# A change to a kernel

A Trainium2 kernel in Tile. Each change is traced through the code before it is run; then its result is given, and at the end why.

## The inputs

From the reference program:

~~~python
D_MODEL = 1024
BATCH = 1
SEQ = 512
DEPTH = 2
MEM_LEN = 256
D_FF = 2816
FFN_RES = 0.5
EPS = 1e-6
MIX_W = D_MODEL
CONV_W = D_MODEL // 4
CONV_LEN = 3
HG_HEAD_DIM = 64
HG_W = 3 * D_MODEL // 8
HG_HEADS = HG_W // HG_HEAD_DIM
HG_EXP_CLIP = 80.0
RW_HEAD_DIM = 64
RW_W = MIX_W - CONV_W - HG_W
RW_HEADS = RW_W // RW_HEAD_DIM
RW_DECAY_RANK = 64
RW_A_RANK = 64
RW_G_RANK = 128
RW_PROJ = 3 * RW_W + RW_DECAY_RANK + RW_A_RANK + RW_G_RANK
RW_SPLITS = (RW_W, 2 * RW_W, 3 * RW_W, 3 * RW_W + RW_DECAY_RANK, 3 * RW_W + RW_DECAY_RANK + RW_A_RANK)
RW_DECAY_SCALE = 0.606531
RW_GN_EPS = 64e-5
CONV_PROJ = 3 * CONV_W
HG_PROJ = 4 * HG_W
IN_W = CONV_PROJ + HG_PROJ + RW_PROJ
CHUNK = 64
XA_HEADS = 4
XA_HEAD_DIM = D_MODEL // XA_HEADS
DEPTH_2 = 1
A_HEADS = 4
A_QK_DIM = 64
A_V_DIM = 2 * A_QK_DIM
B_HEADS = 4
B_HEAD_DIM = 64
DILATED_PATTERNS = ((128, 1), (512, 4), (2048, 16))
DILATED_BLK = 128
C_HEADS = 4
C_HEAD_DIM = 64
IDX_HEADS = 8
IDX_DIM = 64
TOPK_MAX = 256
def setup_inputs(seed=0):
    out = dict(first_inputs(seed))
    for name, value in second_inputs(seed + 1).items():
        if name != "x":
            out[name + "_2"] = value
    return out
def setup_inputs(seed=0):
    import zlib
    import numpy as np
    out = dict(_drawn_inputs(seed))
    spreads = {}
    factors = {'conv_b': 3.071,
     'hgrn_lb_logits': 6.726,
     'hgrn_norm': 4.168,
     'rwkv_k_k': 6.96,
     'rwkv_ln_w': 4.694,
     'xattn_norm': 8.0,
     'mem_norm': 7.561,
     'ffn2_norm': 3.686,
     'lam_q1_2': 5.905,
     'lam_k1_2': 5.002,
     'norm_mem_2': 5.256,
     'norm_memkv_2': 3.691,
     'conv_b_2': 11.724,
     'lam_q2_2': 3.824,
     'lam_k2_2': 3.001}
    for name, (base, spread) in spreads.items():
        noise = np.random.default_rng([zlib.crc32(name.encode()), seed]).standard_normal(out[name].shape)
        drawn = base * np.exp(spread * noise) if base else spread * noise
        out[name] = jnp.asarray(drawn.astype(out[name].dtype))
    for name, factor in factors.items():
        out[name] = (out[name] * factor).astype(out[name].dtype)
    return out
~~~

## The kernel

This version passes the check below. Parts that the changes do not touch are left out, as marked.

~~~python
import math
from contextlib import ExitStack
import numpy as np
import concourse.bass as bass
import concourse.tile as tile
from concourse import mybir
FT = mybir.dt.float32
FR = mybir.dt.float32r
I32 = mybir.dt.int32
AF = mybir.ActivationFunctionType
OP = mybir.AluOpType
AX = mybir.AxisListType
PSUM = bass.MemoryType.PSUM
DRAM = bass.MemoryType.DRAM
S = 512
D = 1024
KD = D // 128
# ... lines 18 to 37 left out
class Cols:
    def __init__(self):
        self.at, self.n = {}, 0
    def add(self, name, n):
        self.at[name] = self.n
        self.n += n
VEC = Cols()
for _l in range(2):
    for _n, _c in (("ffn1_norm", 8), ("mix_norm", 8), ("conv_w", 6), ("conv_b", 2), ("hgrn_norm", 3),
# ... lines 47 to 49 left out
        VEC.add((_n, _l), _c)
for _n, _c in (("final_norm", 8), ("norm_mix_2", 8), ("subln_2", 1), ("norm_mem_2", 8), ("norm_memkv_2", 8),
               ("norm_ffn_2", 8), ("conv_w_2", 132), ("conv_b_2", 44), ("norm_final_2", 8), ("lam", 4)):
    VEC.add((_n, 0), _c)
CST = Cols()
for _n, _c in (("ident", 128), ("ic", 64), ("ones", 1), ("blk2", 2), ("reset", 512), ("smask", 256),
               ("lmask", 384), ("lmaskT", 64), ("causal", 128)):
    CST.add(_n, _c)
def constants():
    p = np.arange(128)
    c = np.zeros((128, CST.n), np.float32)
    def put(name, a):
        c[:, CST.at[name]:CST.at[name] + a.shape[1]] = a
    s, t = (p % 64)[:, None], np.arange(64)[None, :]
    put("ident", np.eye(128))
    put("ic", s == t)
    put("ones", np.ones((128, 1)))
    put("blk2", (p // 64)[:, None] == np.arange(2)[None, :])
    put("reset", np.broadcast_to((np.arange(512) % 64 != 0)[None, :], (128, 512)))
    strict, incl = (s < t) * 1.0, (s <= t) * 1.0
    put("smask", np.concatenate([-strict, incl, -strict, incl], 1))
    def low(r, q, n):
        return ((r // (2 * n) == q // (2 * n)) & (r // n % 2 == 1) & (q // n % 2 == 0)) | (r == q)
    put("lmask", np.concatenate([low(s, t, n) for n in (1, 2, 4, 8, 16, 32)], 1))
    put("lmaskT", low(t, s, 1))
    put("causal", np.where(np.arange(128)[None, :] <= p[:, None], 0.0, NEG))
    hm = np.concatenate([(s // (2 * n) == t // (2 * n)) & (s // n % 2 == 0) & (t // n % 2 == 1)
                         for n in (32, 16, 8, 4, 2, 1)], 1).astype(np.int32)
    dist = 511 - np.arange(640)
    n = np.maximum(dist, 0)
    nf = np.maximum(n, 1).astype(np.float32)
    large = 16 + (np.log(nf / np.float32(16)).astype(np.float32) / np.float32(math.log(128.0))
                  * np.float32(16)).astype(np.int32)
    b = np.where(n < 16, n, np.minimum(large, 31))
    onehot = ((np.arange(32)[:, None] == b[None, :]) & (dist >= 0)[None, :]).astype(np.float32)
    cnt = (dist <= 128) * 1 + ((dist % 4 == 0) & (dist <= 512)) * 1 + (dist % 16 == 0) * 1
    add = np.zeros((12, 640), np.float32)
# ... lines 87 to 99 stand in the diff
    rawp = pool("raw", 3)
# ... lines 101 to 133 stand in the diff
    lmask = [C("lmask", 384)[:, 64 * i:64 * i + 64] for i in range(6)]
    lmaskT = C("lmaskT", 64)
# ... lines 136 to 153 stand in the diff
    def gemm(w, u, act, evict, n=512):
        nk = len(act)
        hi, lo = unit(w, u, nk)
        ps = GP()[:, :n]
        for k, (xh, xl) in enumerate(act):
            c = slice(128 * k, 128 * k + 128)
            P.matmul(ps, lhsT=hi[:, c], rhs=xh, start=(k == 0), stop=False)
            P.matmul(ps, lhsT=hi[:, c], rhs=xl, start=False, stop=False)
            P.matmul(ps, lhsT=lo[:, c], rhs=xh, start=False, stop=(k == nk - 1))
        evict(ps)
    def split(src):
        hi, lo = F(), F()
        A.activation(hi, src, AF.Copy)
        V.tensor_sub(lo, src, hi.bitcast(FT))
        return hi, lo
    def col_sums(src, rhs, w, ntb=4):
        ps = MP()
        for tb in range(ntb):
            P.matmul(ps[:, w * tb:w * tb + w], lhsT=src[:, 128 * tb:128 * tb + 128], rhs=rhs,
                     start=True, stop=True)
        return ps[:, :w * ntb]
    def rows(col, w, ntb=4):
        ps = MP()
        if w == 2:
            wide = T()
            V.tensor_copy(wide.rearrange("p (n e) -> p n e", n=8), bc(col[:, :, None], [128, 8, 64]))
            col = wide
        for tb in range(ntb):
            c = bc(col[:, tb:tb + 1], [128, 128]) if w == 1 else col[:, 128 * tb:128 * tb + 128]
            P.transpose(ps[:, 128 * tb:128 * tb + 128], c, ident)
        return ps[:, :128 * ntb]
    def rstd(ps, n, scale, eps):
        t = SM(n)
        A.activation(t, ps, AF.Sqrt, scale=scale, bias=eps)
        r = SM(n)
        V.reciprocal(r, t)
# ... lines 190 to 199 left out
    def norm_rows():
        return rows(rstd(col_sums(ssq[0], ones, 1), 4, 1.0 / D, epsc[:, 0:1]), 1)
    def norm(gain, l=0):
        rb = norm_rows()
        xs = []
        for j in range(KD):
            t = T()
            V.scalar_tensor_tensor(t, R[j], vc(gain, j, l), rb, op0=OP.mult, op1=OP.mult)
            xs.append(split(t))
        return xs
    for j in range(KD):
        add_sq(j, R[j])
    def add_res(j, ps, scale, last):
        V.scalar_tensor_tensor(R[j], ps, scale, R[j], op0=OP.mult, op1=OP.add)
        if last:
            add_sq(j, R[j])
    def ffn(xn, w_in, w_out, scale, act):
        for th, (k0, n) in enumerate(THIRDS):
            hs = []
            for f in range(k0, k0 + n):
                hs.append(act(f, xn, w_in))
            for j in range(KD):
                gemm(w_out[th], j, hs, lambda ps: add_res(j, ps, scale, th == 2))
    def swiglu(f, xn, w):
        box = {}
        def ev_gate(ps):
            box["g"] = T()
            A.activation(box["g"], ps, AF.Silu)
        def ev_up(ps):
            V.tensor_mul(box["g"], box["g"], ps)
            box["h"] = split(box["g"])
# ... lines 231 to 233 left out
    def conv_glu(f, xn, w):
        box = {}
        def conv(ps, i):
            t = T()
            A.activation(t, ps, AF.Identity, scale=vc("conv_w_2", 88 + i), bias=vc("conv_b_2", i))
            V.scalar_tensor_tensor(t[:, 1:], ps[:, :511], vc("conv_w_2", 44 + i), t[:, 1:], op0=OP.mult, op1=OP.add)
            V.scalar_tensor_tensor(t[:, 2:], ps[:, :510], vc("conv_w_2", i), t[:, 2:], op0=OP.mult, op1=OP.add)
            return t
        def ev_gate(ps):
            box["g"] = conv(ps, f)
            A.activation(box["g"], box["g"], AF.Silu)
        def ev_up(ps):
            t = conv(ps, 22 + f)
            V.tensor_mul(t, t, box["g"])
            box["h"] = split(t)
        gemm(w, 2 * f, xn, ev_gate)
        gemm(w, 2 * f + 1, xn, ev_up)
        return box["h"]
    def mem_kv(mem, gain, l, w):
# ... lines 253 to 259 stand in the diff
            else:
                q = T()
                A.activation(q, t, AF.Square)
                V.tensor_add(s, s, q)
        V.tensor_add(s[:, :256], s[:, :256], s[:, 256:])
        rb = rows(rstd(col_sums(s, ones, 1, 2), 2, 1.0 / D, epsc[:, 0:1]), 1, 2)
        act = []
        for j in range(4):
            t = T()
            for i in range(2):
                c = slice(256 * i, 256 * i + 256)
                V.scalar_tensor_tensor(t[:, c], raw[j][:, c], vc(gain, 2 * j + i, l), rb, op0=OP.mult, op1=OP.mult)
            hi, lo = split(t)
            act += [(hi[:, :256], lo[:, :256]), (hi[:, 256:], lo[:, 256:])]
        ks, vs = [], [[T(), T()], [T(), T()]]
        for j in range(8):
            if j % 2 == 0:
                ks.append(T())
            kd = ks[-1][:, 256 * (j % 2):256 * (j % 2) + 256]
            gemm(w, j, act, lambda ps: A.activation(kd, ps, AF.Copy, scale=1.0 / 16), 256)
        for j in range(8):
# ... lines 281 to 286 left out
            for m in range(2):
                P.transpose(pt[:, 128 * m:128 * m + 128], box["t"][:, 128 * m:128 * m + 128], ident)
# ... lines 289 to 291 left out
    def mem_attn(xn, kv, wq, wo, last=True):
        ks, vs = kv
        os = []
        for h in range(4):
# ... lines 296 to 303 left out
            for tb2 in range(2):
                ps = MP()
                p = T()
                mx = SM(2)
                sm = SM(2)
                rc = SM(2)
                for e in range(2):
                    tb = 2 * tb2 + e
                    for i in range(2):
                        P.matmul(ps[:, 256 * e:256 * e + 256], lhsT=q[i][:, 128 * tb:128 * tb + 128],
# ... lines 314 to 335 left out
        for j in range(KD):
            gemm(wo, j, os, lambda ps: add_res(j, ps, 1.0, last))
    def to_tok(src, dst=None, scale=1.0):
        ps = MP()
        for tb in range(4):
            P.transpose(ps[:, 128 * tb:128 * tb + 128], src(tb), ident)
        if dst is None:
            dst = T()
            A.activation(dst, ps, AF.Copy, scale=scale)
            return dst
        A.activation(dst, ps.rearrange("p (b e) -> p b e", b=4), AF.Copy, scale=scale)
    QUAD = [(hh, cp) for cp in range(2) for hh in range(2)]
    hs_ = lambda h: slice(64 * h, 64 * h + 64)
    def rwkv_pair(i, l, td, sg, r, k, v, wa2, g2):
        pw, pa, pg = MP(), MP(), MP()
        c = slice(128 * i, 128 * i + 128)
        P.matmul(pw, lhsT=wa2[0:64, c], rhs=td[0:64], start=True, stop=True)
        P.matmul(pa, lhsT=wa2[64:128, c], rhs=td[64:128], start=True, stop=True)
        P.matmul(pg, lhsT=g2[:, c], rhs=sg, start=True, stop=True)
        sw, a, g = T(), T(), T()
        A.activation(sw, pw, AF.Sigmoid, bias=vc("rwkv_w0", i, l))
        A.activation(a, pa, AF.Sigmoid, bias=vc("rwkv_a0", i, l))
        A.activation(g, pg, AF.Copy)
        cum = T()
        V.tensor_tensor_scan(cum, reset, sw, 0.0, OP.mult, OP.add)
        c3 = cum.rearrange("p (c t) -> p c t", c=8)
        mid, dl, gl, em = SM(), SM(), SM(), SM()
# ... lines 363 to 365 left out
        V.tensor_sub(c3, c3, bc(mid[:, :, None], [128, 8, 64]))
        A.activation(gl, dl, AF.Exp, scale=-DECAY)
        A.activation(em, mid, AF.Exp, scale=DECAY)
        ep, en = T(), cum
        A.activation(ep, cum, AF.Exp, scale=-DECAY)
        A.activation(en, cum, AF.Exp, scale=DECAY)
        kk = T()
        sq = T()
        A.activation(sq, k, AF.Square, scale=vc("rwkv_k_k", i, l))
        V.tensor_scalar(kk, k, vc("rwkv_k_k", i, l), None, op0=OP.mult)
        n2 = col_sums(sq, blk2, 2)
        nr = SM()
        A.activation(nr, n2, AF.Sqrt)
        V.tensor_scalar(nr, nr, 1e-12, None, op0=OP.max)
        ni = SM()
        V.reciprocal(ni, nr)
# ... lines 382 to 384 left out
        V.scalar_tensor_tensor(k, t, 1.0, k, op0=OP.add, op1=OP.mult)
        rk = t
        V.scalar_tensor_tensor(rk, r, vc("rwkv_r_k", i, l), k, op0=OP.mult, op1=OP.mult)
        bo = SM()
        A.activation(bo, col_sums(rk, blk2, 2), AF.Copy)
        bv = T()
        V.tensor_mul(bv, v, rows(bo, 2))
        b = a
        V.tensor_mul(b, kk, a)
# ... lines 394 to 400 stand in the diff
        V.tensor_mul(a3[:, :, 0], kk3[:, :, 0], em)
        V.tensor_mul(ar[:, 1], r, ep)
        blk = lambda x: (lambda tb: x[:, 128 * tb:128 * tb + 128])
        btok, ktok, vtok = to_tok(blk(b)), to_tok(blk(kt)), to_tok(blk(v))
        wa = [T(), T()]
        wa4 = [x.rearrange("p (b w e) -> p b w e", b=4, w=2) for x in wa]
        ps = MP()
        for tb in range(4):
            P.transpose(ps[:, 128 * tb:128 * tb + 128], ar[:, 0, 128 * tb:128 * tb + 128], ident)
        p4 = ps.rearrange("p (b h e) -> p b h e", b=4, h=2)
        for hh in range(2):
            A.activation(wa4[hh][:, :, 1, :], p4[:, :, hh, :], AF.Copy, scale=-1.0)
        sc = [[T(), T()] for _ in range(2)]
        for q in range(2):
            pq = [MP(), MP()]
            for e in range(2):
                tb = 2 * q + e
                for x, lt in ((0, b), (1, kt)):
                    for hh, cp in QUAD:
                        ch = 2 * tb + cp
                        P.matmul(pq[hh][hs_(cp), 256 * e + 128 * x:256 * e + 128 * x + 128],
                                 lhsT=lt[hs_(hh), 64 * ch:64 * ch + 64],
                                 rhs=ar[hs_(hh), :, 64 * ch:64 * ch + 64], start=True, stop=True)
            for hh in range(2):
                V.tensor_mul(sc[hh][q].rearrange("p (e w) -> p e w", e=2), pq[hh].rearrange("p (e w) -> p e w", e=2),
                             bc(smask[:, None, :], [128, 2, 256]))
# ... lines 427 to 430 left out
        for hh in range(2):
            for q in range(2):
                lt = sc[hh][q].rearrange("p (e w) -> p e w", e=2)[:, :, 0:64]
                G.tensor_add(lt, lt, bc(ic[:, None, :], [128, 2, 64]))
                o = 256 * hh + 128 * q
                V.tensor_mul(Z[:, o:o + 128].rearrange("p (e w) -> p e w", e=2), lt,
                             bc(lmaskT[:, None, :], [128, 2, 64]))
        PR = [(hh, tb) for hh in range(2) for tb in range(4)]
        pc = lambda hh, tb: slice(256 * hh + 64 * tb, 256 * hh + 64 * tb + 64)
        def mm8(lhs, rhs):
            ps = MP()
            for hh, tb in PR:
                for cp in range(2):
                    P.matmul(ps[hs_(cp), pc(hh, tb)], lhsT=lhs(hh, tb)[hs_(cp)], rhs=rhs(hh, tb)[hs_(cp)],
                             start=True, stop=True)
            return ps
        def masked(ps, n):
            x = T()
            V.tensor_mul(x.rearrange("p (b w) -> p b w", b=8), ps.rearrange("p (b w) -> p b w", b=8),
                         bc(lmask[n][:, None, :], [128, 8, 64]))
# ... lines 451 to 455 left out
        at = lambda x: (lambda hh, tb: x[:, pc(hh, tb)])
# ... lines 457 to 507 left out
        py = MP()
# ... lines 509 to 523 left out
        A.activation(mean, col_sums(Y, blk2, 2), AF.Copy, scale=1.0 / 64)
# ... lines 525 to 532 left out
    def hgrn_pair(i, l, q, f, gs, v, lb, omlb):
# ... lines 534 to 548 left out
        def scores(lt, rt, evict):
            pq = [MP(), MP()]
            for tb in range(4):
                for hh, cp in QUAD:
                    c = slice(128 * tb + 64 * cp, 128 * tb + 64 * cp + 64)
                    P.matmul(pq[hh][hs_(cp), 64 * tb:64 * tb + 64], lhsT=lt[hs_(hh), c], rhs=rt[hs_(hh), c],
# ... lines 555 to 558 left out
        scores(k, q, lambda o, p: V.tensor_mul(o, p, bc(ic[:, None, :], [128, 4, 64])))
        for n, h in enumerate((32, 16, 8, 4, 2, 1)):
# ... lines 561 to 564 left out
            V.tensor_sub(v4(e)[:, :, 1, :], v4(b)[:, :, 1, :], bc(ref, [128, nb, h]))
            G.tensor_sub(v4(e)[:, :, 0, :], bc(ref, [128, nb, h]), v4(b)[:, :, 0, :])
            A.activation(e, e, AF.Exp)
            V.tensor_mul(v4(e)[:, :, 1, :], v4(e)[:, :, 1, :], v4(q)[:, :, 1, :])
            V.tensor_mul(v4(e)[:, :, 0, :], v4(e)[:, :, 0, :], v4(k)[:, :, 0, :])
            m = hm[:, 64 * n:64 * n + 64]
            scores(e, e, lambda o, p: V.copy_predicated(o, bc(m[:, None, :], [128, 4, 64]), p))
        tk = lambda x, hh, tb: x[:, 128 * tb + 64 * hh:128 * tb + 64 * hh + 64]
        pn = [MP(), MP()]
        for tb in range(4):
            for hh in range(2):
                for cp in range(2):
                    P.matmul(pn[cp][hs_(hh), 128 * tb:128 * tb + 64], lhsT=tk(ktok, hh, tb)[hs_(cp)],
                             rhs=tk(vtok, hh, tb)[hs_(cp)], start=True, stop=True)
                    P.matmul(pn[cp][hs_(hh), 128 * tb + 64:128 * tb + 128], lhsT=tk(vtok, hh, tb)[hs_(cp)],
# ... lines 580 to 586 left out
        py = MP()
        zc = lambda n: (N if n == 1 else Zs)[:, 0 if n == 1 else 64 * n:64 if n == 1 else 64 * n + 64]
        for n in range(1, 8):
            for hh in range(2):
                P.matmul(py[hs_(hh), 64 * n:64 * n + 64], lhsT=zc(n)[hs_(hh)],
                         rhs=qi[hs_(hh), 64 * n:64 * n + 64], start=True, stop=True)
            if n < 7:
                V.scalar_tensor_tensor(zc(n + 1), zc(n), gl[:, n:n + 1], N[:, 64 * n:64 * n + 64],
                                       op0=OP.mult, op1=OP.add)
        V.tensor_add(o[:, 64:], o[:, 64:], py[:, 64:])
        sq = T()
        A.activation(sq, o, AF.Square)
        rb = rows(rstd(col_sums(sq, blk2, 2), 8, 1.0 / 64, epsc[:, 0:1]), 2)
        V.scalar_tensor_tensor(o, o, vc("hgrn_norm", i, l), rb, op0=OP.mult, op1=OP.mult)
# ... lines 601 to 610 stand in the diff
        def col(evict):
            gemm(w_in, u[0], xn, evict)
            u[0] += 1
        def shifted(m):
            box = {}
            def ev(ps):
                t = T()
                A.activation(t, ps, AF.Copy, scale=omm[:, m:m + 1])
                V.scalar_tensor_tensor(t[:, 1:], ps[:, :511], vc("rwkv_mu", m, l), t[:, 1:], op0=OP.mult, op1=OP.add)
# ... lines 620 to 622 left out
        ys = [None] * KD
        td = shifted(9)
        A.activation(td[0:64], td[0:64], AF.Tanh)
        sg = shifted(10)
        A.activation(sg, sg, AF.Sigmoid)
        for i in range(3):
# ... lines 629 to 631 left out
            ys[5 + i] = rwkv_pair(i, l, td, sg, r, k, v, wa2, g2)
        sm = SM(12)
        lg = [vc("hgrn_lb_logits", 0, m, 3) for m in range(2)]
        V.tensor_max(sm[:, 0:3], lg[0], lg[1])
        e = SM(6)
        for m in range(2):
            V.tensor_sub(e[:, 3 * m:3 * m + 3], lg[m], sm[:, 0:3])
        A.activation(e, e, AF.Exp)
        V.tensor_add(sm[:, 3:6], e[:, 0:3], e[:, 3:6])
        V.reciprocal(sm[:, 6:9], sm[:, 3:6])
        for m in range(2):
            V.tensor_mul(e[:, 3 * m:3 * m + 3], e[:, 3 * m:3 * m + 3], sm[:, 6:9])
        lb, omlb = SM(3), SM(3)
# ... lines 645 to 649 left out
        V.tensor_scalar(lb, lb, 0.0, None, op0=OP.max)
        V.tensor_scalar(omlb, lb, -1.0, 1.0, op0=OP.mult, op1=OP.add)
        for i in range(3):
            box = {}
            def ev_f(ps):
                k, f1, f2, f3, f4 = T(), T(), T(), T(), T()
                A.activation(k, ps, AF.Sigmoid, scale=-1.0)
# ... lines 657 to 660 left out
                V.tensor_scalar(f4, ps, -80.0, 40.0, op0=OP.max, op1=OP.add)
                V.tensor_scalar(f4, f4, 0.0, None, op0=OP.min)
                A.activation(f1, f1, AF.Exp, scale=-1.0)
                A.activation(f1, f1, AF.Ln, bias=1.0)
                V.tensor_sub(f2, f2, f1)
                V.tensor_sub(f2, f2, f4)
                A.activation(f3, f3, AF.Exp, scale=-1.0)
                A.activation(f4, f4, AF.Exp)
                V.scalar_tensor_tensor(f3, f3, lb[:, i:i + 1], f4, op0=OP.mult, op1=OP.add)
                A.activation(f3, f3, AF.Ln)
                V.tensor_add(f2, f2, f3)
                box["f"] = (k, f2)
            def ev_q(ps):
                box["q"] = T()
                A.activation(box["q"], ps, AF.Silu)
# ... lines 676 to 678 left out
            def ev_g(ps):
                box["g"] = T()
                A.activation(box["g"], ps, AF.Silu)
# ... lines 682 to 686 left out
        for i in range(2):
# ... lines 688 to 691 left out
            def ev_x(ps):
                z, t = box["c"], T()
                V.tensor_mul(z, z, ps)
                A.activation(t, z, AF.Identity, scale=vc("conv_w", 4 + i, l), bias=vc("conv_b", i, l))
                V.scalar_tensor_tensor(t[:, 1:], z[:, :511], vc("conv_w", 2 + i, l), t[:, 1:], op0=OP.mult, op1=OP.add)
                V.scalar_tensor_tensor(t[:, 2:], z[:, :510], vc("conv_w", i, l), t[:, 2:], op0=OP.mult, op1=OP.add)
                box["z"] = t
            def ev_b(ps):
                V.tensor_mul(box["z"], box["z"], ps)
                ys[i] = split(box["z"])
            col(ev_c)
            col(ev_x)
            col(ev_b)
# ... lines 705 to 730 stand in the diff
        V.scalar_tensor_tensor(p, ps[:, :w], 0.125, bias[:, off:off + w], op0=OP.mult, op1=OP.add)
        if pen is not None:
            V.tensor_add(p, p, pen)
        mx, sm = SM(1), SM(1)
        V.tensor_reduce(mx, p, AX.X, OP.max, negate=True)
        A.activation(p, p, AF.Exp, bias=mx, accum_out=sm)
        return p, sm
    def qk(q, k, qb, w):
        pq = [MP(), MP()]
        for hh in range(2):
            P.matmul(pq[hh][:, :w], lhsT=q[hs_(hh), 128 * qb:128 * qb + 128], rhs=k[hs_(hh), :w],
                     start=True, stop=True)
        return pq
    def turn(p, qb):
        ps = MP()
        w = 128 * (qb + 1)
        for sb in range(qb + 1):
            P.transpose(ps[:, 128 * sb:128 * sb + 128], p[:, 128 * sb:128 * sb + 128], ident)
# ... lines 749 to 751 left out
    def head_pair(q, k, vtok, bias, pen):
        po = MP()
        for qb in range(4):
# ... lines 755 to 757 left out
            for hh in range(2):
                p, sm = softmax_map(pq[hh], w, bias[hh], 512 - w, pen[qb] if pen else None)
                rc = SM(1)
                V.reciprocal(rc, sm)
                V.tensor_scalar(p, p, rc, None, op0=OP.mult)
                pts.append(turn(p, qb))
            for hh in range(2):
                for sb in range(qb + 1):
                    P.matmul(po[hs_(hh), 128 * qb:128 * qb + 128],
                             lhsT=vtok[:, 128 * sb + 64 * hh:128 * sb + 64 * hh + 64],
                             rhs=pts[hh][:, 128 * sb:128 * sb + 128], start=(sb == 0), stop=(sb == qb))
        return split(po)
    def diff_head(q, k, vtok, bias, lam, sub):
        po = MP()
        for qb in range(4):
            w = 128 * (qb + 1)
            pq = qk(q, k, qb, w)
            p0, s0 = softmax_map(pq[0], w, bias, 512 - w)
            p1, s1 = softmax_map(pq[1], w, bias, 512 - w)
            r0, r1 = SM(1), SM(1)
            V.reciprocal(r0, s0)
            V.reciprocal(r1, s1)
            V.tensor_mul(r1, r1, lam)
# ... lines 781 to 783 left out
            for sb in range(qb + 1):
                P.matmul(po[:, 128 * qb:128 * qb + 128], lhsT=vtok[:, 128 * sb:128 * sb + 128],
# ... lines 786 to 789 left out
        rb = rows(rstd(col_sums(sq, ones, 1), 4, 1.0 / 128, epsc[:, 0:1]), 1)
        V.scalar_tensor_tensor(o, o, sub, rb, op0=OP.mult, op1=OP.mult)
        return split(o)
    def hybrid(xn, w_in, scratch):
# ... lines 794 to 799 left out
            gemm(w_in, u[0], xn, ev)
            u[0] += 1
            return box["t"]
        blk = lambda x: (lambda tb: x[:, 128 * tb:128 * tb + 128])
        ys = [None] * KD
        lp = SM(2)
        V.memset(lp, 0.0)
        for m in range(2):
# ... lines 808 to 814 stand in the diff
        V.tensor_scalar(sub, vc("subln_2"), 1.0 - LAM_INIT, None, op0=OP.mult)
        iq = [col() for _ in range(4)]
        iki = col()
# ... lines 818 to 827 stand in the diff
            w = 128 * (qb + 1)
            acc = T()[:, :w]
            for j in range(4):
                pq = qk(iq[j], ik, qb, w)
                for hh in range(2):
                    t = T()[:, :w]
                    A.activation(t, pq[hh][:, :w], AF.Relu, scale=0.125)
                    sc = iw[:, qb, 2 * j + hh:2 * j + hh + 1]
                    if j == 0 and hh == 0:
                        V.tensor_scalar(acc, t, sc, None, op0=OP.mult)
                    else:
                        V.scalar_tensor_tensor(acc, t, sc, acc, op0=OP.mult, op1=OP.add)
            V.tensor_add(acc[:, w - 128:], acc[:, w - 128:], causal)
            for _ in range(TOPK // 8):
                m8 = SM(8)
# ... lines 843 to 846 left out
            pens.append(pen)
        cq = [col() for _ in range(2)]
        ck = [col() for _ in range(2)]
        cv = [to_tok(blk(col())) for _ in range(2)]
        for h in range(4):
            q, k = col(), col()
            v = to_tok(blk(col()))
            ys[h] = diff_head(q, k, v, load_bias(scratch, h), lam, sub)
        for i in range(2):
            q, k = col(), col()
            v = to_tok(blk(col()))
            ys[4 + i] = head_pair(q, k, v, [load_bias(scratch, 4 + 2 * i + m) for m in range(2)], None)
        for i in range(2):
            ys[6 + i] = head_pair(cq[i], ck[i], cv[i], [load_bias(scratch, 8 + 2 * i + m) for m in range(2)], pens)
# ... lines 861 to 867 stand in the diff
        if upto is not None and step[0] >= upto:
            dump()
            return True
        return False
    def project(ys, w, last=True):
        for j in range(KD):
            gemm(w, j, ys, lambda ps: add_res(j, ps, 1.0, last))
    for l in range(2):
# ... lines 876 to 896 stand in the diff
        add_sq(j, R[j])
    scratch = bias_tables()
    xn = norm("norm_mix_2")
    ys = hybrid(xn, I["hy_in"], scratch)
# ... lines 901 to 920 stand in the diff
        w = np.concatenate([w, np.zeros((k, -n % 128), w.dtype)], 1)
    a = w.reshape(k // 128, 128, -1, 128).transpose(2, 1, 0, 3)
    if blocks is not None:
        a = a[blocks]
    return np.ascontiguousarray(a).reshape(a.shape[0], 128, k)
def _cols(v):
    return np.asarray(v).reshape(-1, 128).T
def layout(inp):
    inp = {k: np.asarray(v) for k, v in inp.items()}
    a = {}
    a["cst"], a["hm"], a["onehot"], a["bias_add"] = constants()
    a["x"] = np.ascontiguousarray(inp["x"][0].T).reshape(KD, 128, S)
    for m, n in (("mem", "mem"), ("mem_2", "mem_2")):
        a[m] = np.ascontiguousarray(
            inp[n][0].T.reshape(4, 2, 128, 256).transpose(0, 2, 1, 3)).reshape(4, 128, 512)
    a["rel_bias"] = np.ascontiguousarray(inp["rel_bias_2"])
    vec = np.zeros((128, VEC.n), np.float32)
    for (n, l), o in VEC.at.items():
        if n == "lam":
            for i, m in enumerate(("lam_q1_2", "lam_k1_2", "lam_q2_2", "lam_k2_2")):
                vec[:64, o + i] = inp[m][0]
            continue
# ... lines 943 to 946 left out
        vec[:, o:o + c.shape[1]] = c
    a["vec"] = vec
    ff = [b for f in range(NFF) for b in (f, NFF + f)]
    for l in range(2):
        for n in ("ffn1", "ffn2"):
            a[f"{n}_in_{l}"] = _pack(inp[f"{n}_w_in"][l], ff)
            for t, (k0, nk) in enumerate(THIRDS):
                a[f"{n}_out{t}_{l}"] = _pack(inp[f"{n}_w_out"][l][128 * k0:128 * (k0 + nk)])
        a[f"mix_in_{l}"] = _pack(inp["w_mix_in"][l], MIX_BLOCKS)
        a[f"mix_out_{l}"] = _pack(inp["w_mix_out"][l])
        a[f"rw_wa2_{l}"] = np.concatenate([inp["rwkv_w2"][l], inp["rwkv_a2"][l]], 0)
        a[f"rw_g2_{l}"] = np.ascontiguousarray(inp["rwkv_g2"][l])
# ... lines 959 to 968 left out
def kernel(**inputs):
    import concourse.bacc as bacc
    from concourse.bass_utils import run_bass_kernel_spmd
    arrays = layout(inputs)
    nc = bacc.Bacc("TRN2", target_bir_lowering=False, num_devices=1)
    aps = {n: nc.dram_tensor(n, v.shape, mybir.dt.from_np(v.dtype), kind="ExternalInput").ap()
           for n, v in arrays.items()}
    out = nc.dram_tensor("out", (KD, 128, S), FT, kind="ExternalOutput").ap()
# ... lines 977 to 980 left out
~~~

## The check

Each version is built for the chip and then run in the instruction-level simulator with its race detector on. The run must end, and the outputs must be finite and agree with the reference within bounds. A version can fail by a data race, a semaphore race, a deadlock, NaN or inf, wrong values, a read of memory that it has not written, or a refusal by the build. The simulator fills memory that was never written with NaN and refuses most reads of bytes that still belong to an earlier tile. Tile gives a tile its slot at its first write; tiles of one tag take their slots in the order in which the code first writes them, while other ready work may be reordered; a deadlock over slots is found when the kernel is built.

## Change 1, to the kernel above

~~~diff
--- before.py
+++ after.py
@@ -87,13 +87,307 @@
     add[4:8] = np.where(cnt > 0, np.log(np.maximum(cnt, 1)), NEG)[None, :]
     add[:, dist < 0] = NEG
     return c, hm, onehot, add
+def _norm(ix, n):
+    a, b, c = ix.indices(n)
+    return max(0, (b - a + c - 1) // c)
+def _groups(side):
+    out, cur = [], None
+    for tok in side.replace("(", " ( ").replace(")", " ) ").split():
+        if tok == "(":
+            cur = []
+        elif tok == ")":
+            out.append(cur)
+            cur = None
+        elif cur is not None:
+            cur.append(tok)
+        else:
+            out.append([tok])
+    return out
+def _shape_of(pat, shape, sizes):
+    left, right = (_groups(x) for x in pat.split("->"))
+    dims = dict(sizes)
+    for g, n in zip(left, shape):
+        known = 1
+        free = None
+        for x in g:
+            if x in dims:
+                known *= dims[x]
+            else:
+                free = x
+        if free is not None:
+            dims[free] = n // known
+    return tuple(math.prod(dims[x] for x in g) for g in right)
+class View:
+    def __init__(self, tile_, shape, ops=()):
+        self.tile, self.shape, self.ops = tile_, tuple(shape), ops
+    def __getitem__(self, ix):
+        ix = ix if isinstance(ix, tuple) else (ix,)
+        shape, d = [], 0
+        for i in ix:
+            if i is None:
+                shape.append(1)
+            elif isinstance(i, slice):
+                shape.append(_norm(i, self.shape[d]))
+                d += 1
+            else:
+                d += 1
+        return View(self.tile, shape + list(self.shape[d:]), self.ops + (("__getitem__", (ix,), {}),))
+    def rearrange(self, pat, **k):
+        return View(self.tile, _shape_of(pat, self.shape, k), self.ops + (("rearrange", (pat,), k),))
+    def to_broadcast(self, shape):
+        return View(self.tile, shape, self.ops + (("to_broadcast", (shape,), {}),))
+    def bitcast(self, dt):
+        return View(self.tile, self.shape, self.ops + (("bitcast", (dt,), {}),))
+    def shift(self, offset, ap):
+        return View(self.tile, [n for _, n in ap], self.ops + (("shift", (offset, ap), {}),))
+    def real(self):
+        x = self.tile.ap
+        for name, a, k in self.ops:
+            if name == "shift":
+                x = bass.AP(tensor=x.tensor, offset=x.offset + a[0], ap=a[1])
+            else:
+                x = getattr(x, name)(*a, **k)
+        return x
+class LazyTile:
+    def __init__(self, pool, shape, dtype, name, tag, key):
+        self.pool, self.shape, self.dtype, self.name, self.tag, self.key = pool, shape, dtype, name, tag, key
+        self.ap = None
+        self.writers, self.readers, self.last = [], [], None
+class Op:
+    __slots__ = ("i", "eng", "meth", "args", "kw", "cost", "deps", "outs", "allocs", "frees", "n", "ready", "start",
+                 "end", "prio", "table", "made", "tag")
+TABLES = {"Exp": ("exp", "lnexp"), "Tanh": ("exp", "sigmoid", "silu"), "Sigmoid": ("sigmoid",), "Silu": ("silu",),
+          "Sqrt": ("sqrt",), "Ln": ("ln", "lnexp")}
+class Program:
+    LAT = 200.0
+    def __init__(self, nc, slots):
+        self.nc, self.slots = nc, slots
+        self.ops = []
+        self.bias = 0
+    def engine(self, name):
+        prog = self
+        class Engine:
+            def __getattr__(self, meth):
+                return lambda *a, **k: prog.add(name, meth, a, k)
+        return Engine()
+    def tile(self, pool, shape, dtype, name, tag, key):
+        return View(LazyTile(pool, shape, dtype, name, tag, key), shape)
+    def add(self, eng, meth, args, kw):
+        o = Op()
+        o.i, o.eng, o.meth, o.args, o.kw = len(self.ops), eng, meth, args, kw
+        o.prio = o.i + self.bias
+        o.allocs, o.frees, o.outs, o.n, o.ready, o.table = [], [], [], 0, 0.0, None
+        views = [x for x in list(args) + list(kw.values()) if isinstance(x, View)]
+        writes = [x for x in (kw.get("out"), kw.get("accum_out")) if isinstance(x, View)]
+        if "out" not in kw and args and isinstance(args[0], View):
+            writes.append(args[0])
+        deps = {}
+        wt = {id(x.tile) for x in writes}
+        for v in views:
+            t = v.tile
+            if not t.writers and id(t) not in wt:
+                raise ValueError(f"{t.name} is read before it is written ({meth})")
+            for d in t.writers:
+                deps[d.i] = d
+            if id(t) in wt:
+                for d in t.readers:
+                    deps[d.i] = d
+        for x in writes:
+            t = x.tile
+            if t.last is None:
+                o.allocs.append(t)
+        for v in views:
+            t = v.tile
+            t.last = o
+            if id(t) in wt:
+                if t.readers or eng != (t.writers[-1].eng if t.writers else eng):
+                    t.writers, t.readers = [o], []
+                else:
+                    t.writers = [o]
+            else:
+                t.readers.append(o)
+        o.deps = list(deps.values())
+        o.cost = self.cost(o, writes[0] if writes else None, views)
+        if eng == "A" and meth == "activation":
+            o.table = TABLES.get(args[2].name if hasattr(args[2], "name") else str(args[2]).split(".")[-1])
+        self.ops.append(o)
+        return o
+    def cost(self, o, out, views):
+        if out is None:
+            return 100.0
+        n = math.prod(out.shape[1:])
+        psum = any(v.tile.key in ("g", "m") for v in views)
+        if o.eng == "P":
+            rhs = o.kw.get("rhs")
+            if rhs is None:
+                return 64.0
+            n = math.prod(rhs.shape[1:])
+            if rhs.tile.dtype == FR:
+                return max(n, 64) / 2.4 + 3
+            half = rhs.shape[0] <= 64 or out.shape[0] <= 64
+            return 4 * max(n, 64) / 2.4 * (0.5 if half else 1.0)
+        if o.eng == "A":
+            ptr = sum(isinstance(o.kw.get(x), View) for x in ("bias", "scale"))
+            return 60.0 + n * 0.833 + 90 * ptr
+        if o.eng == "V":
+            if o.meth == "reciprocal":
+                return 65 + 6.3 * n
+            fast = o.meth in ("tensor_copy", "tensor_scalar") and not psum
+            if o.meth in ("tensor_reduce", "max"):
+                n = math.prod(views[-1].shape[1:])
+            return 65 + n * (0.53 if fast else 1.05)
+        if o.eng == "G":
+            return 160 + n * 2.1
+        return n * out.shape[0] * 4 / 360.0 if out.tile.key != "dram" else n * out.shape[0] * 4 / 180.0
+    def emit(self):
+        import heapq
+        ops = self.ops
+        users = [[] for _ in ops]
+        for o in ops:
+            o.n = len(o.deps)
+            for d in o.deps:
+                users[d.i].append(o)
+            for v in list(o.args) + list(o.kw.values()):
+                if isinstance(v, View) and v.tile.last is o and v.tile not in o.frees:
+                    o.frees.append(v.tile)
+        engines = sorted({o.eng for o in ops})
+        future = {e: [] for e in engines}
+        avail = {e: [] for e in engines}
+        free_at = {e: 0.0 for e in engines}
+        slots = dict(self.slots)
+        level = {k: np.zeros(len(ops) + 1, np.int32) for k in slots}
+        for o in ops:
+            for t in o.allocs:
+                if t.key in slots:
+                    t.first = o.i
+                    level[t.key][o.i:t.last.i + 1] += 1
+        for k, x in level.items():
+            if x.max() > slots[k]:
+                raise RuntimeError(f"{k}: {x.max()} tiles live at instruction {x.argmax()}")
+        waiting = {k: [] for k in slots}
+        unsafe = []
+        releases = []
+        done = [False] * len(ops)
+        oldest, table, order = 0, None, []
+        def fits(o):
+            need = {}
+            for t in o.allocs:
+                if t.key in slots:
+                    need[t.key] = need.get(t.key, 0) + 1
+            for k, n in need.items():
+                if slots[k] < n:
+                    waiting[k].append(o)
+                    return False
+                if o.i > oldest:
+                    over = np.flatnonzero(level[k][oldest:o.i] + n > self.slots[k])
+                    if len(over):
+                        unsafe.append((oldest + int(over[-1]), k, o))
+                        return False
+            return True
+        def again(o, t):
+            o.ready = max(o.ready, t)
+            heapq.heappush(future[o.eng], (o.ready, o.prio, o.i, o))
+        for o in ops:
+            if o.n == 0:
+                heapq.heappush(future[o.eng], (0.0, o.prio, o.i, o))
+        left = len(ops)
+        while left:
+            best = None
+            for e in engines:
+                while True:
+                    t = free_at[e]
+                    f, a = future[e], avail[e]
+                    while f and f[0][0] <= t:
+                        _, p, i, o = heapq.heappop(f)
+                        heapq.heappush(a, (p, i, o))
+                    if a:
+                        s, o = t, a[0][2]
+                    elif f:
+                        s, o = f[0][0], f[0][3]
+                    else:
+                        o = None
+                    break
+                if o is not None and (best is None or s < best[0]):
+                    best = (s, e)
+            if best is None or (releases and releases[0][0] <= best[0]):
+                if not releases:
+                    raise RuntimeError(f"no order found: {slots}, {oldest} {ops[oldest].eng} {ops[oldest].meth}")
+                r, _, t = heapq.heappop(releases)
+                k = t.key
+                slots[k] += 1
+                level[k][oldest:t.last.i + 1] -= 1
+                for o in waiting[k]:
+                    again(o, r)
+                waiting[k] = []
+                for x in unsafe:
+                    if x[1] == k:
+                        again(x[2], r)
+                unsafe = [x for x in unsafe if x[1] != k]
+                continue
+            s, e = best
+            f, a = future[e], avail[e]
+            while f and f[0][0] <= s:
+                _, p, i, o = heapq.heappop(f)
+                heapq.heappush(a, (p, i, o))
+            pick = a[0]
+            if e == "A" and pick[2].table and table not in pick[2].table and s - pick[2].ready < self.patience:
+                for x in sorted(a)[1:24]:
+                    if not x[2].table or table in x[2].table:
+                        pick = x
+                        break
+            if pick is a[0]:
+                heapq.heappop(a)
+            else:
+                a.remove(pick)
+                heapq.heapify(a)
+            o = pick[2]
+            if not fits(o):
+                continue
+            for t in o.allocs:
+                if t.key in slots:
+                    slots[t.key] -= 1
+                    level[t.key][oldest:o.i] += 1
+            cost = o.cost
+            if o.table and table not in o.table:
+                cost += 1283
+                table = o.table[0]
+            o.start = s
+            free_at[e] = s + cost
+            o.end = s + cost + (2000 if e in ("S", "Q") else 0)
+            for t in o.frees:
+                if t.key in slots:
+                    heapq.heappush(releases, (o.end + self.LAT, id(t), t))
+            done[o.i] = True
+            while oldest < len(ops) and done[oldest]:
+                oldest += 1
+            ok = [x for x in unsafe if x[0] < oldest]
+            if ok:
+                unsafe = [x for x in unsafe if x[0] >= oldest]
+                for x in ok:
+                    again(x[2], s)
+            order.append(o)
+            left -= 1
+            for u in users[o.i]:
+                u.n -= 1
+                u.ready = max(u.ready, o.end + (0 if u.eng == e and e not in ("S", "Q") else self.LAT))
+                if u.n == 0:
+                    heapq.heappush(future[u.eng], (u.ready, u.prio, u.i, u))
+        self.length = max(o.end for o in ops)
+        eng = {"P": self.nc.tensor, "V": self.nc.vector, "A": self.nc.scalar, "G": self.nc.gpsimd, "S": self.nc.sync,
+               "Q": self.nc.gpsimd}
+        real = lambda x: x.real() if isinstance(x, View) else x
+        for o in order:
+            for t in o.allocs:
+                t.ap = t.pool.tile(list(t.shape), t.dtype, name=t.name, tag=t.tag)
+            o.made = getattr(eng[o.eng], o.meth)(*[real(x) for x in o.args], **{k: real(x) for k, x in o.kw.items()})
+    patience = 3000.0
 def build(tc, I, out, upto=None):
     nc = tc.nc
     ctx = ExitStack()
     with ctx:
-        _build(ctx, tc, nc, I, out, upto)
+        prog = _build(ctx, tc, nc, I, out, upto)
+        prog.emit()
 def _build(ctx, tc, nc, I, out, upto):
-    V, A, G, P = nc.vector, nc.scalar, nc.gpsimd, nc.tensor
     pool = lambda name, bufs, **k: ctx.enter_context(tc.tile_pool(name=name, bufs=bufs, **k))
     con = pool("con", 1)
     resp = pool("res", 1)
@@ -101,33 +395,37 @@
     wp = pool("w", 3)
     tp = pool("t", 66)
     arp = pool("ar", 2)
-    smp = pool("sm", 16)
+    smp = pool("sm", 48)
     gps = pool("gps", 3, space=PSUM)
     mps = pool("mps", 5, space=PSUM)
     dram = pool("dram", 1, space=DRAM)
+    ctx.enter_context(tc.manual_schedule())
+    prog = Program(nc, {"raw": 3, "wh": 3, "wl": 3, "t": 66, "ar": 2, "s": 48, "g": 3, "m": 5})
+    V, A, G, P, SY, Q = (prog.engine(x) for x in "VAGPSQ")
     cnt = [0]
     def nm(s):
         cnt[0] += 1
         return f"{s}{cnt[0]}"
+    def CT(shape, dtype, name, p=None):
+        return prog.tile(p or con, shape, dtype, name, name, "c")
     def T():
-        return tp.tile([128, 512], FT, name=nm("t"), tag="t")
+        return prog.tile(tp, [128, 512], FT, nm("t"), "t", "t")
     def F():
-        return tp.tile([128, 512], FR, name=nm("f"), tag="t")
+        return prog.tile(tp, [128, 512], FR, nm("f"), "t", "t")
     def SM(n=8):
-        t = smp.tile([128, 16], FT, name=nm("s"), tag="s")
-        return t[:, :n]
+        return prog.tile(smp, [128, 16], FT, nm("s"), "s", "s")[:, :n]
     def GP():
-        return gps.tile([128, 512], FT, name=nm("gp"), tag="gp")
+        return prog.tile(gps, [128, 512], FT, nm("gp"), "gp", "g")
     def MP():
-        return mps.tile([128, 512], FT, name=nm("mp"), tag="mp")
+        return prog.tile(mps, [128, 512], FT, nm("mp"), "mp", "m")
     def bc(ap, shape):
         return ap.to_broadcast(shape)
-    cst = con.tile([128, CST.n], FT, name="cst")
-    nc.sync.dma_start(cst, I["cst"])
-    vec = con.tile([128, VEC.n], FT, name="vec")
-    nc.sync.dma_start(vec, I["vec"])
-    hm = con.tile([128, 384], I32, name="hm")
-    nc.sync.dma_start(hm, I["hm"])
+    cst = CT([128, CST.n], FT, "cst")
+    SY.dma_start(cst, I["cst"])
+    vec = CT([128, VEC.n], FT, "vec")
+    SY.dma_start(vec, I["vec"])
+    hm = CT([128, 384], I32, "hm")
+    SY.dma_start(hm, I["hm"])
     C = lambda n, w=None: cst[:, CST.at[n]:CST.at[n] + w]
     ident, ic, ones, blk2 = C("ident", 128), C("ic", 64), C("ones", 1), C("blk2", 2)
     reset, smask, causal = C("reset", 512), C("smask", 256), C("causal", 128)
@@ -136,18 +434,18 @@
     def vc(name, i=0, l=0, n=1):
         o = VEC.at[(name, l)] + i
         return vec[:, o:o + n]
-    epsc = con.tile([128, 2], FT, name="epsc")
+    epsc = CT([128, 2], FT, "epsc")
     V.memset(epsc[:, 0:1], EPS)
     V.memset(epsc[:, 1:2], 64e-5)
-    R = [resp.tile([128, 512], FT, name=f"R{j}") for j in range(KD)]
+    R = [CT([128, 512], FT, f"R{j}", resp) for j in range(KD)]
     for j in range(KD):
-        nc.sync.dma_start(R[j], I["x"][j])
+        SY.dma_start(R[j], I["x"][j])
     def unit(w, u, nk):
         n = nk * 128
-        raw = rawp.tile([128, 1024], FT, name=nm("raw"), tag="raw")
-        nc.sync.dma_start(raw[:, :n], w[u])
-        hi = wp.tile([128, 1024], FR, name=nm("wh"), tag="wh")
-        lo = wp.tile([128, 1024], FR, name=nm("wl"), tag="wl")
+        raw = prog.tile(rawp, [128, 1024], FT, nm("raw"), "raw", "raw")
+        SY.dma_start(raw[:, :n], w[u])
+        hi = prog.tile(wp, [128, 1024], FR, nm("wh"), "wh", "wh")
+        lo = prog.tile(wp, [128, 1024], FR, nm("wl"), "wl", "wl")
         A.activation(hi[:, :n], raw[:, :n], AF.Copy)
         V.tensor_sub(lo[:, :n], raw[:, :n], hi[:, :n].bitcast(FT))
         return hi, lo
@@ -253,7 +551,7 @@
         raw, s = [], T()
         for j in range(4):
             t = T()
-            nc.sync.dma_start(t, mem[j])
+            SY.dma_start(t, mem[j])
             raw.append(t)
             if j == 0:
                 A.activation(s, t, AF.Square)
@@ -394,7 +692,7 @@
         V.tensor_mul(b, b, en)
         kt = k
         V.tensor_mul(kt, k, en)
-        ar = arp.tile([128, 2, 512], FT, name=nm("ar"), tag="ar")
+        ar = prog.tile(arp, [128, 2, 512], FT, nm("ar"), "ar", "ar")
         kk3, ep3 = (x.rearrange("p (c t) -> p c t", c=8) for x in (kk, ep))
         a3, q3 = (ar[:, x].rearrange("p (c t) -> p c t", c=8) for x in range(2))
         V.tensor_mul(a3[:, :, 1:], kk3[:, :, 1:], ep3[:, :, :63])
@@ -601,10 +899,10 @@
         V.tensor_mul(o, o, gs)
         return split(o)
     def mixer(l, xn, w_in, w_out):
-        wa2 = con.tile([128, 384], FT, name=f"wa2_{l}", tag="wa2")
-        nc.sync.dma_start(wa2, I[f"rw_wa2_{l}"])
-        g2 = con.tile([128, 384], FT, name=f"g2_{l}", tag="g2")
-        nc.sync.dma_start(g2, I[f"rw_g2_{l}"])
+        wa2 = T()[:, :384]
+        SY.dma_start(wa2, I[f"rw_wa2_{l}"])
+        g2 = T()[:, :384]
+        SY.dma_start(g2, I[f"rw_g2_{l}"])
         omm = SM(11)
         V.tensor_scalar(omm, vc("rwkv_mu", 0, l, 11), -1.0, 1.0, op0=OP.mult, op1=OP.add)
         u = [0]
@@ -705,26 +1003,25 @@
         return ys
     def bias_tables():
         oh = [T()[:32], T()[:32]]
-        nc.sync.dma_start(oh[0], I["onehot"][:, 0:512])
-        nc.sync.dma_start(oh[1][:, :128], I["onehot"][:, 512:640])
+        SY.dma_start(oh[0], I["onehot"][:, 0:512])
+        SY.dma_start(oh[1][:, :128], I["onehot"][:, 512:640])
         ad = [T()[:12], T()[:12]]
-        nc.sync.dma_start(ad[0], I["bias_add"][:, 0:512])
-        nc.sync.dma_start(ad[1][:, :128], I["bias_add"][:, 512:640])
+        SY.dma_start(ad[0], I["bias_add"][:, 0:512])
+        SY.dma_start(ad[1][:, :128], I["bias_add"][:, 512:640])
         tab = SM(12)[:32]
-        nc.sync.dma_start(tab, I["rel_bias"])
-        scratch = dram.tile([12, 640], FT, name="bias_rows")
+        SY.dma_start(tab, I["rel_bias"])
+        scratch = prog.tile(dram, [12, 640], FT, "bias_rows", "bias_rows", "dram")
         for m, w in ((0, 512), (1, 128)):
             ps = MP()
             P.matmul(ps[:12, :w], lhsT=tab, rhs=oh[m][:, :w], start=True, stop=True)
             V.tensor_add(ad[m][:, :w], ad[m][:, :w], ps[:12, :w])
-            nc.sync.dma_start(scratch[:, 512 * m:512 * m + w], ad[m][:, :w])
-        wide = dram.tile([12, 128, 640], FT, name="bias_wide")
-        nc.sync.dma_start(wide, bc(scratch[:, None, :], [12, 128, 640]))
+            SY.dma_start(scratch[:, 512 * m:512 * m + w], ad[m][:, :w])
+        wide = prog.tile(dram, [12, 128, 640], FT, "bias_wide", "bias_wide", "dram")
+        SY.dma_start(wide, bc(scratch[:, None, :], [12, 128, 640]))
         return wide
     def load_bias(scratch, h):
         t = T()
-        m = scratch[h]
-        nc.sync.dma_start(t, bass.AP(tensor=m.tensor, offset=m.offset + 127, ap=[[639, 128], [1, 512]]))
+        SY.dma_start(t, scratch[h].shift(127, [[639, 128], [1, 512]]))
         return t
     def softmax_map(ps, w, bias, off, pen=None):
         p = T()[:, :w]
@@ -808,7 +1105,7 @@
             V.tensor_mul(lp[0:64, m:m + 1], vc("lam", 2 * m)[0:64], vc("lam", 2 * m + 1)[0:64])
         ps = MP()
         P.matmul(ps[:, 0:2], lhsT=bc(ones, [128, 128]), rhs=lp, start=True, stop=True)
-        le, lam, sub = SM(2), con.tile([128, 1], FT, name="lam"), con.tile([128, 1], FT, name="sub")
+        le, lam, sub = SM(2), CT([128, 1], FT, "lam"), CT([128, 1], FT, "sub")
         A.activation(le, ps[:, 0:2], AF.Exp)
         V.tensor_sub(lam, le[:, 0:1], le[:, 1:2])
         V.tensor_scalar(lam, lam, LAM_INIT, None, op0=OP.add)
@@ -818,10 +1115,10 @@
         ps = MP()
         for tb in range(4):
             P.transpose(ps[:, 128 * tb:128 * tb + 128], iki[:, 128 * tb:128 * tb + 128], ident)
-        iw = con.tile([128, 4, 8], FT, name="iw")
+        iw = CT([128, 4, 8], FT, "iw")
         A.activation(iw, ps.rearrange("p (b c) -> p b c", b=4)[:, :, 64:72], AF.Copy, scale=8.0 ** -0.5)
         ik = T()
-        nc.sync.dma_start(ik[64:128], iki[0:64])
+        SY.dma_start(ik[64:128], iki[0:64])
         V.tensor_copy(ik[0:64], iki[0:64])
         pens = [None]
         for qb in range(1, 4):
@@ -861,7 +1158,7 @@
         return ys
     def dump():
         for j in range(KD):
-            nc.sync.dma_start(out[j], R[j])
+            SY.dma_start(out[j], R[j])
     step = [0]
     def stop():
         step[0] += 1
@@ -876,21 +1173,21 @@
         xn = norm("ffn1_norm", l)
         ffn(xn, I[f"ffn1_in_{l}"], [I[f"ffn1_out{t}_{l}"] for t in range(3)], 0.5, swiglu)
         if stop():
-            return
+            return prog
         xn = norm("mix_norm", l)
         ys = mixer(l, xn, I[f"mix_in_{l}"], None)
         kv = mem_kv(I["mem"], "mem_norm", l, I[f"xa_kv_{l}"])
         project(ys, I[f"mix_out_{l}"])
         if stop():
-            return
+            return prog
         xn = norm("xattn_norm", l)
         mem_attn(xn, kv, I[f"xa_q_{l}"], I[f"xa_o_{l}"])
         if stop():
-            return
+            return prog
         xn = norm("ffn2_norm", l)
         ffn(xn, I[f"ffn2_in_{l}"], [I[f"ffn2_out{t}_{l}"] for t in range(3)], 0.5, swiglu)
         if stop():
-            return
+            return prog
     rb = norm_rows()
     for j in range(KD):
         V.scalar_tensor_tensor(R[j], R[j], vc("final_norm", j), rb, op0=OP.mult, op1=OP.mult)
@@ -901,20 +1198,21 @@
     kv = mem_kv(I["mem_2"], "norm_memkv_2", 0, I["m_kv"])
     project(ys, I["hy_out"])
     if stop():
-        return
+        return prog
     xn = norm("norm_mem_2")
     mem_attn(xn, kv, I["m_q"], I["m_o"])
     if stop():
-        return
+        return prog
     xn = norm("norm_ffn_2")
     ffn(xn, I["up"], [I[f"down{t}"] for t in range(3)], 1.0, conv_glu)
     if stop():
-        return
+        return prog
     rb = norm_rows()
     for j in range(KD):
         t = T()
         V.scalar_tensor_tensor(t, R[j], vc("norm_final_2", j), rb, op0=OP.mult, op1=OP.mult)
-        nc.sync.dma_start(out[j], t)
+        SY.dma_start(out[j], t)
+    return prog
 def _pack(w, blocks=None):
     k, n = w.shape
     if n % 128:
~~~

### Trace

1. The diff, hunk by hunk.
- Adds `View`, `LazyTile`, `Op`, `Program`: every instruction is recorded, ordered by a list scheduler in `emit`, then traced; `pool.tile` is called at the allocating op.
- `sm` pool goes from 16 to 48 bufs; `tc.manual_schedule()` entered; slot table for raw, wh, wl, t, ar, s, g, m.
- `epsc`, `R`, `raw`, `hi`, `lo` become lazy tiles; `CT` uses the name as tag and key "c".
- `mem_kv` load and `ar` go through `prog`.
- `wa2`, `g2` move from `con` to tag "t".
- `bias_tables`: DRAM tiles `scratch`, `wide` lazy; `load_bias` uses `shift`.
- `lam`, `sub`, `iw` via `CT`; `ik` DMA via `SY`.
- `dump`, the returns and the last store go through `SY` and `return prog`.

2. Pool lifetime. `build` calls `prog.emit()` inside `with ctx:`, so the pools are open when `t.pool.tile(...)` runs. All `pool(...)` calls precede `manual_schedule`. Closed by the indentation of `prog.emit()`.

3. Dependency tracking in `add`. Any op touching a tile depends on `t.writers`; a writer also depends on `t.readers`; afterwards `t.writers = [o]` in both branches. Can an earlier partial writer be lost? `epsc`: memset 1 writes column 0, memset 2 depends on memset 1, readers depend on memset 2. The chain is transitive. `ik`: the DMA writes `ik[64:128]`, the copy into `ik[0:64]` depends on it, `qk` depends on the copy. `scratch`: DMA m=0, then m=1, then the broadcast read. In the else branch `readers` is already empty. The emitted order is therefore topological at whole-tile granularity.

4. Matmul groups. In `gemm`, the 3·nk matmuls into `ps` are chained as successive writers, so `start=(k == 0)` is emitted first and `stop` last. Other groups may interleave, into other tiles. `head_pair`: qb=0 writes `po[0:64,0:128]` then `po[64:128,0:128]`; qb=3 runs sb=0..3 per hh; the order within `po` is the source order. The Trainium skill, "PSUM — Partial Sum Buffer", says a starting matmul clears written-bits only in its own bank and quadrants, so interleaving across live tiles in separate banks leaves these sums alone.

5. Write detection. Writes are `out=`, `accum_out=` or `args[0]`. `A.activation(p, p, AF.Exp, bias=mx, accum_out=sm)` records `sm` and `p`; `writes[0]` is `sm`, which only distorts the cost. Stores with a plain AP first (`out[j]`) record no write, cost 100, and read their tile. `V.copy_predicated(o, mask, p)` counts `o` as written and depends on the previous writer, which keeps the earlier scores. An instruction with a second positional output, or a View inside a list, would be missed; none is printed, and the top-k lines 843 to 846 are left out.

6. `View` surface. It offers slicing, `rearrange`, `to_broadcast`, `bitcast`, `shape`. Is `_shape_of` right for `"p (b w e) -> p b w e", b=4, w=2` on [128,512]? known=8, e=64, result (128,4,2,64). `ar[:, x]` drops a dim to [128,512]; `col[:, :, None]` gives [128,8,1]. `scratch[:, None, :]` gives [12,1,640]. `real()` replays the same calls on the true tile, so shapes feed only the cost. Left-out lines using another AP method would raise; they cannot be traced.

7. `load_bias`. `scratch[h].shift(127, ...)` builds the same AP as before. Last element of partition 127: 127 + 639·127 + 511 = 81791, below 128·640 = 81920, and all of `wide` is written by the broadcast DMA. In bounds.

8. The level check, `x.max() > slots[k]` raises. `level` counts each tile from first write to last use in source order. For raw, one tile lives from its DMA to the `tensor_sub`: peak 1. For wh and wl: peak 1 per `gemm`. For g: 1. For m: `rwkv_pair` holds `pw, pa, pg`, 3; `head_pair` holds `po`, two `pq` and one `turn` tile, at most 4; `norm` holds `rb` alone. For t, the passing code gave slots by first write in source order with 66 bufs, so its peak is likely at most 66.

9. New load on "t". `wa2`, `g2` add two tiles from the start of `mixer` to the third `rwkv_pair`. Live at i=2: `xn` 16, `ys[5]`, `ys[6]` 4, `td`, `sg` 2, r, k, v 3, new 2: 27, leaving 39 for the pair's temporaries. Printed ones: sw, a, g, cum, ep, kk, sq, bv, three token tiles, `wa` 2, `sc` 4, Z, masked products: near 20, several dead early. The larger peak looks to be in `hybrid`: `xn` 16, `pens` 3, cq, ck, cv 6, `ys` up to 10, which this hunk leaves alone. Lines 457 to 507 are left out; the printed count leaves room.

10. Reads of `wa2`, `g2`. `wa2[0:64, c]`, `wa2[64:128, c]`, `g2[:, c]` with c up to 256:384 lie inside `[:, :384]`, which the DMA fills on 128 partitions. Layer 1 gets fresh tiles. No unwritten column is read.

11. Scheduler progress. `fits` admits a later op early only if `level[k][oldest:o.i] + n` stays within the slots; on admission it raises `level[oldest:o.i]`, on release it lowers `level[oldest:last+1]`. Do these cancel? From the current `oldest` upward a tile contributes +1 through `last`, and release removes exactly that range. The oldest op waits only for tiles whose last use is already scheduled, and their releases are in the heap. A parked op returns through `again` on release or when `oldest` passes. "no order found" is not reached.

12. Slot deadlock in the emitted order. A slot is returned only after `t.last` is in `order`; every other accessor has to precede the next allocation too. Suspicion: `t.last` is the last reader in source order, yet readers are not chained. Example: `raw` is read by A, then V; V's subtract also needs `hi`, so it is last. `xn` tiles are read by matmuls of different `gemm` calls, and `k` by both A and V; a source-last reader may be scheduled before an earlier one. The model then frees the slot early while Tile's release waits for all accessors. A new tile written in between waits for the straggler; it deadlocks when no other slot is free and the straggler sits behind the waiter on a queue or needs its data, directly or through other work. Priority is source index, so stragglers are rare, and 66 and 48 slots give slack; PSUM tiles with two readers are the tighter case, though most have one evicting reader. Possible, not shown.

13. Semaphores and hidden state. No wait is added or removed by hand; Tile derives them from the traced accesses. The Trainium skill, "DVE: scalar operands, raw-bit mode, write accounting and state across instructions", warns that state carried in flops is invisible to access-pattern analysis; `V.tensor_tensor_scan` is a single instruction and no multi-instruction sequence is printed.

14. Space. `sm`: [128,16] fp32 is 64 B per partition; 32 more bufs add 2 to 4 KiB with padding, while `wa2`, `g2` leave `con`, minus 3072 B. Main terms: t 132 KiB, w 24, raw 12, res 16, ar 8, cst 1410·4 = 5640 B, hm 1536 B, vec under 2 KiB: about 201 KiB plus `sm` at 3 to 6 KiB, against about 208. In bytes: 196608 + 5640 + 1536 + about 2000 + 6144 = 211928, under about 212800 in the padded case; tight but inside. PSUM stays 3 + 5 banks.

15. Weighing. No certain fault is found. The possible ones rank: slot deadlock at build (step 12), SBUF refusal (step 14), an unseen untracked operand (step 5). The riskiest new access is the reordered read of partially written tiles such as `ik`, closed by `for d in t.writers: deps[d.i] = d`. The forecast is a pass.

Verdict before the run: it passes the check (chance of passing: 62 in 100).

### Result

The version deadlocked.

~~~text
DeadlockException: Deadlock detected!
Tile raw940_5290 (needed by I-5291, InstDMACopy from kernel.py::382) is waiting for a slot of tag 'raw' of pool 'raw' (bufs=3); all of that tag's slots are held by raw878_4317, raw883_4506, raw931_4682.
Tile gp819_5034 (needed by I-5035, InstMatmult from kernel.py::382) is waiting for a slot of tag 'gp' of pool 'gps' (bufs=3); all of that tag's slots are held by gp800_4062, gp809_4283, gp814_4475.
If the tiles on a line above must be live at the same time, raise bufs= for their tag or give some of them another tag.
  line 1275, in kernel: with tile.TileContext(nc) as tc:
~~~

## Trying a fix

Step 12 found this: `emit` frees at `t.last`. gp819_5034 was admitted though gp800, gp809 and gp814 each still had accessors behind I-5035; raw940_5290 likely queues behind unsplit raw878, raw883, raw931. The model must return a slot only after every accessor is ordered.

~~~diff
--- before.py
+++ after.py
@@ -154,4 +154,5 @@
         self.ap = None
         self.writers, self.readers, self.last = [], [], None
+        self.uses, self.end = 0, 0.0
 class Op:
     __slots__ = ("i", "eng", "meth", "args", "kw", "cost", "deps", "outs", "allocs", "frees", "n", "ready", "start",
@@ -249,6 +250,7 @@
                 users[d.i].append(o)
             for v in list(o.args) + list(o.kw.values()):
-                if isinstance(v, View) and v.tile.last is o and v.tile not in o.frees:
+                if isinstance(v, View) and v.tile not in o.frees:
                     o.frees.append(v.tile)
+                    v.tile.uses += 1
         engines = sorted({o.eng for o in ops})
         future = {e: [] for e in engines}
@@ -356,6 +358,8 @@
             o.end = s + cost + (2000 if e in ("S", "Q") else 0)
             for t in o.frees:
-                if t.key in slots:
-                    heapq.heappush(releases, (o.end + self.LAT, id(t), t))
+                t.uses -= 1
+                t.end = max(t.end, o.end)
+                if t.uses == 0 and t.key in slots:
+                    heapq.heappush(releases, (t.end + self.LAT, id(t), t))
             done[o.i] = True
             while oldest < len(ops) and done[oldest]:
~~~

Each tile now counts its accessing instructions, so a slot is handed on only behind all of them in the emitted order, for every tag. `level` still covers each tile through `last.i`, and a straggler has a smaller index, so the oldest instruction always finds a slot and "no order found" stays unreachable. No buffer is added. Left are the tight SBUF total and value or race faults that the deadlock hid, in lines not printed. Chance of passing: 82 in 100.

The patched version passed the check.

The pass confirms that counting every accessor removes the slot cycle; the patched version was not run on a chip. It does not show which reader straggled: the message names none, and "likely queues behind unsplit raw878, raw883, raw931" stays an inference. The patch cures the fault for the check. It gives up only the model's early frees, adds no dependency between instructions, and covers all tags, so no further place needs mending.

## Why change 1 failed

Tile releases a slot only after all accessors of its tile, while `add` leaves the readers of one tile unchained, so the last in source order need not be emitted last. The rule comes from the code and the message. Before the change Tile itself did both the ordering and the slot allocation, so no second slot model could disagree with it. `ev_f` is a likely place for the straggler, since `A.activation(k, ps, AF.Sigmoid, scale=-1.0)` is independent of the later VectorE reads of `ps`.

On a chip. The build stops while the instructions are being ordered, so no program exists and nothing reaches a chip.

The trace in hindsight. Step 12 found the mechanism and let it go: "Priority is source index, so stragglers are rare, and 66 and 48 slots give slack; PSUM tiles with two readers are the tighter case, though most have one evicting reader." It assumed rarity without listing the readers of the three-slot 'gp' tiles. `ev_f` reads `ps` from ScalarE and from VectorE with no dependency between them, and `patience = 3000.0` lets ScalarE put off a table switch by picking from `sorted(a)[1:24]`, so source order among readers is not kept. Step 8 counted the peak of several slot keys, 1 for g, in source order; that is what the level check tests, but it says nothing of the emitted order. Step 14 miscounted `cst`: its columns add to 1539, not 1410, so 6156 B and a sum of 212444 B. It also left out `epsc`, `lam`, `sub` and `iw` in `con`, at most 224 B when each is padded to 32 B, which makes about 212668 B, still under about 212800. The patched version keeps these pools and operands and passes, so neither the space suspicion nor the untracked operand of step 5 was a fault. Step 15 ranked the deadlock first yet forecast a pass.

To carry over. When a change adds its own instruction scheduler with a slot model, check that a slot is freed only after every accessor of the tile is emitted, not after the last one in source order. Test it on the tags with the fewest slots whose tiles have independent readers on two engines.
